# Transformer layer with two attention branches, gates and a SiLU feed-forward

A Trainium2 kernel in Tile, and a series of changes to it. Each change is traced through the code, then its result is given.

The kernel records every operation as an `Op` with the engines that may do it, a function, and the buffers behind the tokens it reads and writes; `run` later calls the functions and places the buffers. Tokens such as `(t, "h")` name a part of a buffer, and `op` makes an operation depend on the last writers of what it reads and on the writers and readers of what it writes. Matrix products on TensorE use a float32r high part and a low remainder of each operand, accumulated in PSUM banks. The string `ORDER` gives the sequence of steps: query, key and value projections, `T` for the rotary turn, `A` and `B` for attention units, and `G` or `g` for gates. [P, 512] slots of one slab tag, sorted into classes, hold weights, heads, probabilities and values.

## The inputs

The reference program's inputs, by name, type and shape:

~~~text
x: float32 [1, 512, 1024]
w_in: float32 [1, 1024, 3840]
a_sink: float32 [1, 16]
w_gate: float32 [1, 1024, 2048]
b_gate: float32 [1, 2048]
w_br_a: float32 [1, 1024, 1024]
w_br_b: float32 [1, 256, 1024]
w_out: float32 [1, 1024, 1024]
ln1_g: float32 [1, 1024]
ln1_b: float32 [1, 1024]
w_ff_gate: float32 [1, 1024, 2816]
w_ff_up: float32 [1, 1024, 2816]
w_ff_down: float32 [1, 2816, 1024]
ln2_g: float32 [1, 1024]
ln2_b: float32 [1, 1024]
~~~

## The kernel

This version passes the check below. Parts that the changes do not touch are left out, as marked.

~~~python
import heapq
from collections import deque
from contextlib import ExitStack
import concourse.bass as bass
import concourse.tile as tile
from concourse import mybir
from concourse._compat import with_exitstack
F32 = mybir.dt.float32
F32R = mybir.dt.float32r
BF16 = mybir.dt.bfloat16
AF = mybir.ActivationFunctionType
ALU = mybir.AluOpType
P = 128
S = 512
D = 1024
KD = D // P
DFF = 2816
NFF = DFF // P
NR = 4
ALPHA = 2.0 ** 0.25
LN_EPS = 1e-5
BIG = 3.0e38
U_KA = 0
U_QA = U_KA + 2
U_VA = U_QA + 8
U_QKB = U_VA + 2
U_V0 = U_QKB + 12
U_VB = U_V0 + 2
U_GATE = U_VB + 4
U_BRA = U_GATE + 16
U_BRB = U_BRA + 8
U_OUT = U_BRB + 2
U_FF = U_OUT + 8
U_DOWN = U_FF + 2 * NFF
N_UNITS = U_DOWN + NFF
PE, ACT, DVE, POOL, SP = "PE", "ACT", "DVE", "POOL", "SP"
HOP, HOP_PE, SAME = 0.20, 0.33, 0.11
BIAS = 0.2
SPARE, SPARE2 = 18, 8
BRANCHES = "a0 a1 a2 b0 a3 b1 b2 a4 b3 b4 a5 b5 b6 a6 b7 a7"
N_BEGIN = 2
N_HALF = 3
N_LAST1, N_LAST = 5, 4
BANKS = dict(dense=3, s=2, tb=2, o=1, d=8)
UNITS = 2
SPIN = 4
CUTS = ((0, 128), (128, 256), (256, 512))
FIRST = {("k", 0): (-1000, -998.2, -997.2), ("q", 0): (-998.8, -998.1, -997.1), ("v", 0): (-998.7, -998, -997),
         ("k", 1): (-996.9,), ("q", 1): (-996.7,), ("v", 1): (-996.6,),
         "x": (-999.9, -998.5, -997.5, -996.95, -996.8, -996.5, -996.4, -996.3)}
N_WS, N_WHL, N_ATT, N_WHL1, N_TWO = 6, 16, 16, 40, 4
N_CHUNK, N_PAIR, N_WF, N_WS2, N_WHL2 = 3, 3, 9, 9, 20
STEPS = {6 * c + f: [(c, n) for n in ns] for c in range(3)
         for f, ns in ((6, (0, 1)), (7, (2,)), (8, (3,)), (9, (4,)), (10, (5,)), (11, (6,))) if 6 * c + f < 22}
STEPS[21] = [(2, 4), (2, 5), (2, 6)]
ORDER = """
VA q1 T G q2 A0 q3 q4 G k1 T G A1 q5 G q6 q7 T A2 G G A3 G
Q00 K00 T Q01 K01 T Q02 K02 T V0 V B0 B1 g2 Q10 K10 T Q11 K11 T Q12 K12 T B2 B3 g7
"""
class Buf:
    def __init__(self, kind, cls, make):
        self.keys, self.make = (kind,) + (cls if isinstance(cls, tuple) else (cls,)), make
        self.tile = None
        self.users = 0
        self.end = 0.0
    @property
    def t(self):
        return self.tile
class Op:
    __slots__ = ("alts", "fn", "prio", "left", "ready", "succ", "bufs", "new", "done", "eng", "strict", "moves", "urgent")
class Program:
    def __init__(self, limits):
        self.limits = limits
        self.used = {k: 0 for k in limits}
        self.ops = []
        self.writer, self.readers = {}, {}
        self.T = 0.0
        self.spare = SPARE
        self.strict = False
        self.urgent = False
    @staticmethod
    def buf_of(tok):
        return tok[0] if isinstance(tok, tuple) else tok
    def op(self, alts, fn, reads=(), writes=(), prio=0.0, after=(), abs_prio=None, moves=0.0):
        o = Op()
        o.urgent = self.urgent
        o.alts, o.fn = alts, fn
        o.prio = (self.T + prio if abs_prio is None else abs_prio, len(self.ops))
        o.ready, o.done, o.eng = 0.0, None, None
        deps = set(a for a in after if a is not None)
        for t in reads:
            deps.update(self.writer.get(t, ()))
        for t in writes:
            deps.update(self.writer.get(t, ()))
            deps.update(self.readers.get(t, ()))
        deps.discard(o)
        for t in reads:
            self.readers.setdefault(t, []).append(o)
        for t in writes:
            self.writer[t] = [o]
            self.readers[t] = []
        o.bufs, o.new = [], []
        o.strict, o.moves = self.strict, moves
        for t in list(reads) + list(writes):
            b = self.buf_of(t)
            if b not in o.bufs:
                o.bufs.append(b)
                b.users += 1
        o.succ = []
        o.left = len(deps)
        for d in deps:
            d.succ.append(o)
        self.ops.append(o)
        return o
# ... lines 115 to 137 left out
    def run(self):
# ... lines 139 to 143 left out
        dma = [0.0, 0.0]
        def add(o):
            heapq.heappush(times, o.ready)
            for e, _ in o.alts:
                pending[e].append(o)
# ... lines 149 to 233 left out
    def stuck(self, pending):
        raise RuntimeError("no operation can go on: " + str(self.used) + str(
            {e: [(o.prio, [b.keys for b in o.bufs if b.tile is None]) for o in v[:6]]
             for e, v in pending.items()}))
def act(n, psum=False, extra=0):
    return (0.052 if psum else 0.094) + 0.000833 * n + 0.093 * extra
def dve(n, fast=False, extra=0.0):
    return 0.069 + (0.00074 if fast else 0.00104) * n + extra
def pe(n):
    return max(0.11, 0.0133 + n / 2400)
@with_exitstack
def hybrid_layer(ctx: ExitStack, tc: tile.TileContext, wpack, xT, xtok, sink, bgate,
# ... lines 246 to 248 left out
    slab = ctx.enter_context(tc.tile_pool(name="slab", bufs=1))
    dram = ctx.enter_context(tc.tile_pool(name="dram", bufs=1, space=bass.MemoryType.DRAM))
    psum = ctx.enter_context(tc.tile_pool(name="psum", bufs=8, space=bass.MemoryType.PSUM))
    N_SLOT = 85 - 2 * N_TWO
# ... lines 253 to 258 left out
    def name(s):
        cnt[0] += 1
        return f"{s}{cnt[0]}"
    def slot(dt=F32, cls=None):
        cls = cls or "gen"
        return Buf("slot", cls, lambda: slab.tile([P, S], dt, tag="slab", bufs=N_SLOT, name=name("sl")))
    def bank(cls):
        return Buf("bank", cls, lambda: psum.tile([P, S], F32, tag="bank", bufs=8, name=name("ps")))
    def two(dt=F32R):
        return Buf("two", None, lambda: slab.tile([P, 2, S], dt, tag="two", bufs=N_TWO, name=name("tw")))
    def x4():
        return Buf("x4", None, lambda: slab.tile([P, 4, S], F32R, tag="x4", bufs=4, name=name("x4")))
    def stats():
        return Buf("st", None, lambda: slab.tile([P, 96], F32, tag="st", bufs=4, name=name("st")))
    def fixed(shape, nm):
        b = Buf("fixed", None, None)
        b.tile = slab.tile(shape, F32, tag=nm, bufs=1, name=nm)
        return b
    def copy(eng, dst, src):
        if eng == ACT:
            nc.scalar.activation(dst, src, AF.Copy)
        else:
            nc.vector.tensor_copy(dst, src)
    def f32(ap):
        return ap.bitcast(F32)
    def load(b, src, cost=0.73, prio=0.0, abs_prio=None, dst=None, after=()):
        return op([(SP, cost)], lambda e: nc.sync.dma_start(dst() if dst else b.t, src), writes=[b],
                  prio=prio, abs_prio=abs_prio, after=after)
    def cp_alts(n, ps=False):
        return [(ACT, act(n, ps)), (DVE, dve(n, not ps))]
    def cp64():
        return [(ACT, act(S, extra=1.3)), (DVE, 0.45)]
    def split(src, h, l, prio=0.0, abs_prio=None, hold=()):
        op(cp_alts(S), lambda e: copy(e, h.t, src.t), reads=[src], writes=[h, *hold], prio=prio,
           abs_prio=abs_prio)
        op([(DVE, dve(S))], lambda e: nc.vector.tensor_tensor(l.t, src.t, f32(h.t), op=ALU.subtract),
           reads=[src, h], writes=[l], prio=prio, abs_prio=abs_prio)
    LOOK, LOOK_E, LOOK_W, LOOK_U, LOOK_T = 130.0, 80.0, 30.0, 15.0, (-300.0, -118.0, -114.5, -108.0)
    def half_unit(u, j, look=LOOK):
        st, h, l = slot(F32, "ws"), slot(F32R, "whl"), slot(F32R, "whl")
        load(st, wpack[u, :, j * S:(j + 1) * S], prio=-look)
        split(st, h, l, prio=-look, hold=[(l, "room")])
        return h, l
# ... lines 302 to 320 left out
    def wtok(b, c):
        for c0, c1 in pieces.get(b, ()):
            if c0 <= c < c1:
                return (b, c0)
        return b
    def unit(u, look=LOOK):
        return [half_unit(u, 0, look), half_unit(u, 1, look)]
    ident = fixed([P, P], "ident")
    nsink = fixed([P, 16], "nsink")
    bg = fixed([P, 16], "bg")
    eps = fixed([P, 1], "eps")
    warm = slab.tile([P, S], BF16, tag="warm", bufs=1, name="warm")
    warmb = Buf("fixed", None, None)
    warmb.tile = warm
    op([(DVE, 0.3)], lambda e: nc.vector.memset(warm, 0.0), writes=[warmb], abs_prio=-2000)
    wps = bank("tb")
    def spin(e):
        for i in range(2):
            mm(wps.t, warm[:, :P], warm, start=True, stop=True)
    for i in range(SPIN):
        op([(PE, 0.86)], spin, reads=[warmb], writes=[wps], abs_prio=-2000 + i)
    xh4, xl4 = [x4(), x4()], [x4(), x4()]
    xh = [lambda k=k: xh4[k // 4].t[:, k % 4] for k in range(KD)]
    xl = [lambda k=k: xl4[k // 4].t[:, k % 4] for k in range(KD)]
    def xtok_of(k):
        return [(xh4[k // 4], k % 4), (xl4[k // 4], k % 4)]
    first = {}
    for j in range(2):
        for w, u in (("k", U_KA), ("q", U_QA), ("v", U_VA)):
            first[w, j] = half_unit_by(u, j, ((0, S),) if j else CUTS, FIRST[w, j])
    for j in range(KD):
        st, ap = slot(F32, "xs"), FIRST["x"][j]
        load(st, xT[j], abs_prio=ap)
        th, tl = xtok_of(j)
        op(cp_alts(S), lambda e, j=j, st=st: copy(e, xh[j](), st.t), reads=[st], writes=[th], abs_prio=ap)
        op([(DVE, dve(S))], lambda e, j=j, st=st: nc.vector.tensor_tensor(
            xl[j](), st.t, f32(xh[j]()), op=ALU.subtract), reads=[st, th], writes=[tl], abs_prio=ap)
    cosT, sinT, mA, mB = slot(), slot(), slot(), slot()
    for t_, src, ap in ((cosT, ropec, -119.5), (sinT, ropes, -119.4)):
        for i in range(8):
            op([(POOL, 1.0)], lambda e, t_=t_, i=i, src=src: nc.gpsimd.dma_start(t_.t[16 * i:16 * i + 16], src[0:16]),
               writes=[(t_, i)], abs_prio=ap, moves=0.1)
    load(mA, maska, abs_prio=-119.3, dst=lambda: mA.t[:, :384])
    load(nsink, sink.partition_broadcast(P), 0.1, abs_prio=-119.2)
    load(ident, identd, 0.2, abs_prio=-119.1)
    load(bg, bgate, 0.1, abs_prio=-119)
    op([(DVE, 0.08)], lambda e: nc.vector.tensor_scalar(nsink.t, nsink.t, -1.0, None, op0=ALU.mult),
       reads=[nsink], writes=[nsink], abs_prio=-119)
    op([(DVE, 0.06)], lambda e: nc.vector.memset(eps.t, LN_EPS), writes=[eps], abs_prio=-2000)
    def feat_k(ps, wu, k, mov, toks, nk=KD, col=None, n0=0, n1=S):
        j, c = col(k) if col else (k // 4, (k % 4) * P)
        wh, wl = wu[j]
        mh, ml = mov[0][k], mov[1][k]
        def go(e):
            a, b = wh.t[:, c:c + P], wl.t[:, c:c + P]
            x0, x1 = mh()[:, n0:n1], ml()[:, n0:n1]
            o = ps.t[:, n0:n1]
            mm(o, a, x0, start=(k == 0), stop=False)
            mm(o, a, x1, start=False, stop=False)
            mm(o, b, x0, start=False, stop=(k == nk - 1))
        op([(PE, 3 * pe(n1 - n0))], go, reads=[wtok(wh, c), wtok(wl, c), *toks(k)], writes=[ps])
        pr.T += 3 * pe(n1 - n0)
    XM = (xh, xl)
    def feat_x(ps, wu):
        for k in range(KD):
            feat_k(ps, wu, k, XM, xtok_of)
    EV, NOW = -100.0, -300.0
    SHUF = [*range(8, 16), *range(0, 8), *range(24, 32), *range(16, 24)]
    class Turn:
        def __init__(self):
            self.m, self.t = [], slot()
        def add(self, ps, post, *args):
            raw, n = slot(), len(self.m)
            op(cp_alts(S, True), lambda e: copy(e, raw.t, ps.t), reads=[ps], writes=[raw], prio=EV)
            for hh in range(2):
                op([(SP, 0.1)], lambda e, a=64 * hh, d=32 * n + 16 * hh: nc.sync.dma_start(
                    self.t.t[d:d + 16], raw.t[a:a + 16]), reads=[raw], writes=[(self.t, n, hh)], prio=EV)
            heads = [tuple(slot(F32R) for _ in range(2 - (post is q_post))) for _ in range(2)]
            self.m.append((raw, heads, post, args))
            return [post.head(h, hh, *args) for hh, h in enumerate(heads)]
        def turn(self):
            n = len(self.m)
            t, w = self.t, slot()
            r = slice(0, 32 * n)
            toks = [(t, i, hh) for i in range(n) for hh in range(2)]
            op([(DVE, dve(S, extra=0.03))], lambda e: nc.vector.stream_shuffle(w.t[r], t.t[r], SHUF), reads=toks,
               writes=[w], prio=EV)
            op([(DVE, dve(S))], lambda e: nc.vector.tensor_tensor(t.t[r], t.t[r], cosT.t[r], op=ALU.mult),
               reads=[*toks, *[(cosT, i) for i in range(8)]], writes=[t], prio=EV)
            op([(DVE, dve(S))], lambda e: nc.vector.tensor_tensor(w.t[r], w.t[r], sinT.t[r], op=ALU.mult),
               reads=[w, *[(sinT, i) for i in range(8)]], writes=[w], prio=EV)
            op([(DVE, dve(S))], lambda e: nc.vector.tensor_tensor(t.t[r], t.t[r], w.t[r], op=ALU.add),
               reads=[t, w], writes=[t], prio=EV)
            for i, (raw, heads, post, args) in enumerate(self.m):
                for hh in range(2):
                    op([(SP, 0.1)], lambda e, raw=raw, a=64 * hh, d=32 * i + 16 * hh: nc.sync.dma_start(
                        raw.t[a:a + 16], t.t[d:d + 16]), reads=[t, raw], writes=[(raw, hh)], prio=EV)
                post(raw, heads, *args)
    def view(ap, nt, src):
        if nt == 0:
            return ap
        if src:
            return ap.rearrange("p (r t i) -> p t r i", r=4, t=nt)
        return ap.rearrange("p (t r i) -> p t r i", r=4, t=nt)
    def q_post(R, heads, nt, kv_half):
        for hh in range(2):
            a = 64 * hh
            hr = 64 * kv_half[hh]
            lr = 64 - hr
            t, = heads[hh]
            op(cp64(), lambda e, t=t, a=a, hr=hr: copy(
                e, view(t.t[hr:hr + 64], nt, False), view(R.t[a:a + 64], nt, True)),
               reads=[R, (R, hh)], writes=[(t, "h"), (t, "room")], prio=EV)
            op([(DVE, dve(S, extra=0.11))], lambda e, t=t, a=a, hr=hr, lr=lr: nc.vector.tensor_tensor(
                view(t.t[lr:lr + 64], nt, False), view(R.t[a:a + 64], nt, True),
                view(f32(t.t[hr:hr + 64]), nt, False), op=ALU.subtract),
               reads=[R, (R, hh), (t, "h")], writes=[(t, "l")], prio=EV)
    q_post.head = lambda h, hh, nt, kv_half: (h[0], 64 * kv_half[hh])
    def k_post(R, heads, nt):
        for hh in range(2):
            a, c = 64 * hh, 64 - 64 * hh
            t, kl = heads[hh]
            for d, key in ((a, "h"), (c, "d")):
                op(cp64(), lambda e, t=t, a=a, d=d: copy(
                    e, view(t.t[d:d + 64], nt, False), view(R.t[a:a + 64], nt, True)),
                   reads=[R, (R, hh)], writes=[(t, key), (kl, "room" + key)], prio=EV)
            op([(DVE, dve(S, extra=0.11))], lambda e, t=t, kl=kl, a=a: nc.vector.tensor_tensor(
                view(kl.t[a:a + 64], nt, False), view(R.t[a:a + 64], nt, True),
                view(f32(t.t[a:a + 64]), nt, False), op=ALU.subtract),
               reads=[R, (R, hh), (t, "h")], writes=[(kl, "h")], prio=EV)
            op(cp64(), lambda e, kl=kl, a=a, c=c: copy(e, kl.t[c:c + 64], f32(kl.t[a:a + 64])),
               reads=[(kl, "h")], writes=[(kl, "d")], prio=EV)
    k_post.head = lambda h, hh, nt: h
    def k_sides(R, heads):
        for hh in range(2):
            a, c = 64 * hh, 64 - 64 * hh
            for i, t in enumerate(heads[hh]):
                src = lambda i=i, a=a: R.t[a:a + 64, 256 * i:256 * i + 256].rearrange("p (r c) -> p r c", r=2)
                at = lambda d, x, t=t: t.t[d:d + 64].rearrange("p (r x c) -> p r x c", r=2, x=2)[:, :, x]
                for d, key in ((a, "h"), (c, "d")):
                    op([(ACT, act(256, extra=1.3)), (DVE, 0.26)], lambda e, d=d, src=src, at=at: copy(e, at(d, 0), src()),
                       reads=[R, (R, hh)], writes=[(t, key)], prio=EV)
                op([(DVE, dve(256, extra=0.08))], lambda e, src=src, at=at, a=a: nc.vector.tensor_tensor(
                    at(a, 1), src(), f32(at(a, 0)), op=ALU.subtract), reads=[R, (R, hh), (t, "h")],
                   writes=[(t, "l")], prio=EV)
                op([(ACT, act(256, extra=1.3)), (DVE, 0.26)], lambda e, at=at, a=a, c=c: copy(
                    e, at(c, 1), f32(at(a, 1))), reads=[(t, "l")], writes=[(t, "m")], prio=EV)
    k_sides.head = lambda h, hh: h
    def scores(o_of, q, qc, k, kc, n):
        (qt, hr), (kt, kl) = q, k
        def go():
            o = o_of()
            mm(o, qt.t[:, qc:qc + P], kt.t[:, kc:kc + n], start=True, stop=False, skip_group_check=True)
            mm(o, qt.t[:, qc:qc + P], kl.t[:, kc:kc + n], start=False, stop=True, skip_group_check=True)
        return go, [(qt, "h"), (qt, "l"), (kt, "h"), (kt, "d"), (kl, "h"), (kl, "d")]
    def turned_values(u, nt, turn_by=0, done=None):
        src = []
        w = S // nt
        for i in range(2):
            ps = done
            if i or not done:
                ps = bank("dense")
                feat_x(ps, unit(u + i))
            t = slot()
            def evac(e, t=t, ps=ps):
                s = view(ps.t, nt, True)
                if turn_by:
                    copy(e, view(t.t[:, turn_by * w:], nt - turn_by, False), s[:, :nt - turn_by])
                    copy(e, view(t.t[:, :turn_by * w], turn_by, False), s[:, nt - turn_by:])
                else:
                    copy(e, view(t.t, nt, False), s)
            op(cp_alts(S, True), evac, reads=[ps], writes=[t], prio=EV)
            src.append(t)
        res = []
        for b in range(NR):
            pb = bank("tb")
            def turn(e, pb=pb, b=b):
                for i in range(2):
                    nc.tensor.transpose(pb.t[:, i * P:(i + 1) * P], src[i].t[:, b * P:(b + 1) * P], ident.t)
            op([(PE, 0.22)], turn, reads=[*src, ident], writes=[pb])
            res.append(value_split(pb))
        return res
# ... lines 503 to 512 left out
    def vtok(t):
        return [(t, "h"), (t, "l")]
    def token_values():
# ... lines 516 to 524 left out
        for r in range(NR):
            ps = bank("dense")
            for k in range(KD):
                wh, wl = parts_[k]
                def go(e, ps=ps, k=k, wh=wh, wl=wl, r=r):
                    a, b = xh[k]()[:, r * P:(r + 1) * P], xl[k]()[:, r * P:(r + 1) * P]
                    mm(ps.t, a, wh.t, start=(k == 0), stop=False)
                    mm(ps.t, a, wl.t, start=False, stop=False)
                    mm(ps.t, b, wh.t, start=False, stop=(k == KD - 1))
# ... lines 534 to 539 left out
    def normalise(p_of, tok, n, f_of, ftok):
        def go(e):
            if e == ACT:
                nc.scalar.activation(p_of(), p_of(), AF.Copy, scale=f_of())
            else:
                nc.vector.tensor_scalar(p_of(), p_of(), f_of(), None, op0=ALU.mult)
        op([(ACT, act(n, extra=1)), (DVE, dve(n, True))], go, reads=[tok, ftok], writes=[tok])
    def turned_probs(srcs, toks):
        pb = bank("tb")
        def go(e):
            for i, s in enumerate(srcs):
                nc.tensor.transpose(pb.t[:, i * P:(i + 1) * P], s(), ident.t)
# ... lines 552 to 559 left out
    def unit_a(g, b, qs, kk, vs):
# ... lines 561 to 563 left out
        U = Buf("unit", None, lambda: True)
        st = stats()
        ps_ = []
        for h in range(4):
# ... lines 568 to 575 left out
            op([(DVE, dve(n, extra=0.06))], lambda e, p=p, sb=sb, c=c, h=h: nc.vector.tensor_tensor_reduce(
                out=p.t[:, :n], in0=sb.t[:, :n], in1=mA.t[:, m0:m0 + n], scale=-0.125,
                scalar=nsink.t[:, c:c + 1], op0=ALU.add, op1=ALU.min, accum_out=st.t[:, h:h + 1]),
               reads=[sb, mA, nsink, (p, "s")], writes=[p, (st, "m", h)])
            exps.append(op([(ACT, act(n + 1, extra=2))], lambda e, p=p, h=h: nc.scalar.activation(
                p.t[:, :n + 1], p.t[:, :n + 1], AF.Exp, bias=st.t[:, h:h + 1], scale=-1.0,
                accum_out=st.t[:, 4 + h:5 + h]), reads=[p, (st, "m", h)], writes=[p, (st, "l", h)]))
        op([(DVE, 0.12)], lambda e: nc.vector.reciprocal(st.t[:, 8:12], st.t[:, 4:8]),
           reads=[(st, "l", h) for h in range(4)], writes=[(st, "r")])
        for h in range(4):
            normalise(lambda h=h: ps_[h].t[:, :n], ps_[h], n, lambda h=h: st.t[:, 8 + h:9 + h], (st, "r"))
        o = bank("o")
        for j, kb in enumerate(kbs):
            hh, ll = turned_probs([lambda h=h, j=j: ps_[h].t[:, j * P:(j + 1) * P] for h in range(4)], ps_)
            def pv(e, j=j, kb=kb, hh=hh, ll=ll):
                v = vs[kb].t.rearrange("p (h c) -> p h c", h=4)[:, g, :]
                mm(o.t, v, hh.t, start=(j == 0), stop=False)
                mm(o.t, v, ll.t, start=False, stop=(j == len(kbs) - 1))
            op([(PE, 2 * pe(S))], pv, reads=[hh, ll, *vtok(vs[kb])], writes=[o])
        t = slot(F32, "att")
        op(cp_alts(S, True), lambda e: copy(e, t.t[0:64], o.t[64:128]), reads=[o], writes=[t])
        def add(e):
            for a in range(2):
                dst = oa2[g].t[64 * a:64 * a + 64].rearrange("p m (r t i) -> p m r t i", r=4, t=4)[:, :, :, b]
                x, y = [v[0:64].rearrange("p (m a r i) -> p m a r i", m=2, a=2, r=4)[:, :, a] for v in (o.t, t.t)]
                nc.vector.tensor_tensor(dst, x, y, op=ALU.add)
        lasts.append(op([(DVE, 0.67)], add, reads=[o, t, (U, 0)], writes=[(oa2[g], b)]))
    def unit_b(hs, q, k, v0, v1, v2):
        U = Buf("unit", None, lambda: True)
        st = stats()
        pn = [slot(F32, "att"), slot(F32, "att")]
        pd = [slot(F32, "att"), slot(F32, "att")]
        win = [(64, 256), (0, 256), (0, 256), (0, 192)]
        def zero(e):
            nc.gpsimd.memset(pn[0].t[:, 0:64], 0.0)
            nc.gpsimd.memset(pn[1].t[:, 448:512], 0.0)
        op([(POOL, 0.3)], zero, reads=[(q[2][0], "l"), (k[2][1], "m")], writes=[(pn[0], "z"), (pn[1], "z"), (U, 0)])
        for half in range(2):
            sb = bank("s")
            gos, toks = [], []
            for b in (2 * half, 2 * half + 1):
                w0, w1 = win[b]
                c = (b % 2) * 256
                go, tk = scores(lambda sb=sb, c=c, w0=w0, w1=w1: sb.t[:, c + w0:c + w1],
                                q[0], b * P, k[0], b * P - 64 + w0, w1 - w0)
                gos.append(go)
                toks += tk
            op([(PE, 4 * pe(256))], lambda e, gos=gos: [g() for g in gos], reads=toks + [(U, 0)], writes=[sb])
            for b in (2 * half, 2 * half + 1):
                w0, w1 = win[b]
                c = (b % 2) * 256
                op([(DVE, dve(256, extra=0.06))], lambda e, sb=sb, b=b, c=c, w0=w0, w1=w1, half=half:
                   nc.vector.tensor_tensor_reduce(
                       out=pn[half].t[:, c + w0:c + w1], in0=sb.t[:, c + w0:c + w1], in1=mB.t[:, w0:w1],
                       scale=-0.125, scalar=BIG, op0=ALU.add, op1=ALU.min, accum_out=st.t[:, b:b + 1]),
                   reads=[sb, mB, (pn[half], "z")], writes=[(pn[half], b), (st, "m", b)])
                exps.append(op([(ACT, act(256, extra=2))], lambda e, b=b, c=c, w0=w0, w1=w1, half=half:
                            nc.scalar.activation(
                                pn[half].t[:, c + w0:c + w1], pn[half].t[:, c + w0:c + w1], AF.Exp,
                                bias=st.t[:, b:b + 1], scale=-1.0, accum_out=st.t[:, 16 + b:17 + b]),
                    reads=[(pn[half], b), (st, "m", b)], writes=[(pn[half], b), (st, "l", b)]))
        for half in range(2):
            for r in (2 * half, 2 * half + 1):
                c = (r % 2) * 256
                sb = bank("s")
                def go(e, sb=sb, r=r, c=c):
                    for g in (1, 2):
                        mm(sb.t.rearrange("p (x g c) -> p x g c", x=2, g=2)[:, :, g - 1],
                           q[g][0].t[:, r * P:(r + 1) * P],
                           k[g][r // 2].t[:, c:c + 256].rearrange("p (x c) -> p x c", x=2),
                           start=True, stop=True, skip_group_check=True)
                toks = [(q[g][0], w) for g in (1, 2) for w in "hl"] + [(k[g][r // 2], w) for g in (1, 2) for w in "hdlm"]
                op([(PE, 2 * pe(256))], go, reads=toks + [(U, 0)], writes=[sb])
                op([(DVE, dve(256))], lambda e, sb=sb, c=c, half=half: nc.vector.tensor_tensor(
                    pd[half].t[:, c:c + 256], sb.t[:, 0:256], mB.t[:, 256:512], op=ALU.add), reads=[sb, mB],
                   writes=[(pd[half], r)])
                op([(DVE, dve(256, extra=0.06))], lambda e, sb=sb, r=r, c=c, half=half:
                   nc.vector.tensor_tensor_reduce(
                       out=pd[half].t[:, c:c + 256], in0=sb.t[:, 256:512], in1=pd[half].t[:, c:c + 256],
                       scale=-0.125, scalar=BIG, op0=ALU.add, op1=ALU.min, accum_out=st.t[:, 4 + r:5 + r]),
                   reads=[sb, (pd[half], r)], writes=[(pd[half], r), (st, "m", 4 + r)])
                exps.append(op([(ACT, act(256, extra=2))], lambda e, r=r, c=c, half=half: nc.scalar.activation(
                    pd[half].t[:, c:c + 256], pd[half].t[:, c:c + 256], AF.Exp, bias=st.t[:, 4 + r:5 + r],
                    scale=-1.0, accum_out=st.t[:, 20 + r:21 + r]),
                    reads=[(pd[half], r), (st, "m", 4 + r)], writes=[(pd[half], r), (st, "l", 4 + r)]))
        for r in range(NR):
            def cross(e, r=r):
                for b in range(NR):
                    x, y = slice(32 * b, 32 * b + 32), slice(32 * r, 32 * r + 32)
                    nc.gpsimd.tensor_copy(st.t[x, 12 + r:29 + r:16], st.t[y, b:17 + b:16])
                    nc.gpsimd.tensor_copy(st.t[y, 8 + b:25 + b:16], st.t[x, 4 + r:21 + r:16])
            op([(POOL, 2.07)], cross, reads=[(st, w, i) for w in "ml" for i in range(8)],
               writes=[(st, "x", r)])
        def merge1(e):
            t = st.t
            nc.vector.tensor_tensor(t[:, 32:40], t[:, 0:8], t[:, 8:16], op=ALU.min)
            nc.vector.tensor_tensor(t[:, 40:48], t[:, 32:40], t[:, 0:8], op=ALU.subtract)
            nc.vector.tensor_tensor(t[:, 48:56], t[:, 32:40], t[:, 8:16], op=ALU.subtract)
        def merge2(e):
            t = st.t
            nc.vector.tensor_tensor(t[:, 56:72], t[:, 40:56], t[:, 16:32], op=ALU.mult)
            nc.vector.tensor_tensor(t[:, 72:80], t[:, 56:64], t[:, 64:72], op=ALU.add)
            nc.vector.reciprocal(t[:, 80:88], t[:, 72:80])
            nc.vector.tensor_tensor(t[:, 88:96], t[:, 40:48], t[:, 80:88], op=ALU.mult)
        op([(DVE, 0.5)], merge1, reads=[(st, "x", r) for r in range(NR)], writes=[(st, "d")])
        exps.append(op([(ACT, 0.12)], lambda e: nc.scalar.activation(st.t[:, 40:56], st.t[:, 40:56], AF.Exp),
                       reads=[(st, "d")], writes=[(st, "d")]))
        op([(DVE, 0.74)], merge2, reads=[(st, "d")], writes=[(st, "f")])
        for b in range(NR):
            half, c = b // 2, (b % 2) * 256
            w0, w1 = win[b]
            normalise(lambda half=half, c=c, w0=w0, w1=w1: pn[half].t[:, c + w0:c + w1], (pn[half], b), 256,
                      lambda b=b: st.t[:, 88 + b:89 + b], (st, "f"))
        for r in range(NR):
# ... lines 690 to 697 left out
            def pv(e, g=g, vs=vs, hh=hh, ll=ll):
                for r in range(NR):
                    v = vs[r].t.rearrange("p (h c) -> p h c", h=4)[:, hs, :]
                    c = slice(r * P, (r + 1) * P)
                    mm(o.t[:, c], v, hh.t[:, c], start=(g == 1 and r == 0), stop=False, skip_group_check=True)
                    mm(o.t[:, c], v, ll.t[:, c], start=False, stop=False, skip_group_check=True)
            op([(PE, 8 * pe(P))], pv, reads=[hh, ll] + [x for t in vs for x in vtok(t)], writes=[o])
        def window(b, low):
            half, c = b // 2, (b % 2) * 256 + (0 if low else P)
            return lambda: pn[half].t[:, c:c + P]
# ... lines 708 to 715 left out
            def pv(e, ms=ms, hh=hh, ll=ll):
                for n, m in enumerate(ms):
                    v = v0[m].t.rearrange("p (h c) -> p h c", h=4)[:, hs, :]
                    dst = o.t.rearrange("p (r b i) -> p r b i", r=4, b=4)
                    dst = dst[:, :, m - 1:m + 1] if m else dst[:, :, 0:4:3]
                    for part in (hh, ll):
                        src = part.t[:, n * 256:(n + 1) * 256].rearrange("p (b r i) -> p r b i", b=2, r=4)
                        mm(dst, v, src, start=False, stop=(m == 0 and part is ll), skip_group_check=True)
# ... lines 724 to 732 left out
    def gate(f, put=False):
# ... lines 734 to 739 left out
        if put:
            d = Buf("dram", None, lambda: dram.tile([P, S], F32, name=name("gz")))
            op([(SP, 0.73)], lambda e: nc.sync.dma_start(d.t, t.t), reads=[t], writes=[d], prio=EV)
            away[f] = d
    def dense(u, *post):
        ps = bank("dense")
        feat_x(ps, unit(u))
        return env["turn"].add(ps, *post)
    psk, psq, psv = bank("dense"), bank("dense"), bank("dense")
    for k in range(KD):
        for w, ps in (("k", psk), ("q", psq), ("v", psv)):
            feat_k(ps, [first[w, 0], first[w, 1]], k, XM, xtok_of)
    env = {"gate": 0, "qs": {}, "ks": {}, "turn": Turn()}
    ka = env["turn"].add(psk, k_post, 4)
    qa = env["turn"].add(psq, q_post, 4, (0, 0))
    load(mB, maskb, prio=0)
    def step(w):
        if w == "T":
            env["turn"].turn()
            env["turn"] = Turn()
        elif w == "VA":
            env["va"] = turned_values(U_VA, 4, 0, psv)
        elif w[0] == "q":
            i = int(w[1])
            kv = (i // 2) % 2
            qa.extend(dense(U_QA + i, q_post, 4, (kv, kv)))
        elif w == "k1":
            ka.extend(dense(U_KA + 1, k_post, 4))
        elif w[0] == "A":
            g = int(w[1])
            for b in range(NR):
                unit_a(g, b, qa[4 * g:4 * g + 4], ka[g], env["va"])
        elif w[0] in "gG":
            for _ in range(int(w[1:] or 1)):
                gate(env["gate"], w[0] == "G")
                env["gate"] += 1
        elif w[0] in "QK":
            pair, g = int(w[1]), int(w[2])
            u = U_QKB + 6 * pair + 2 * g + (w[0] == "K")
            if w[0] == "Q":
                env["qs"][pair, g] = dense(u, q_post, 4 if g == 0 else 0, (0, 1))
            else:
                env["ks"][pair, g] = dense(u, k_sides) if g else dense(u, k_post, 8)
        elif w == "V0":
            env["v0"] = turned_values(U_V0, 8, 1)
        elif w == "V":
            env["v1"], env["v2"] = token_values()
        elif w[0] == "B":
            hs = int(w[1])
            unit_b(hs, [env["qs"][hs // 2, g][hs % 2] for g in range(3)],
                   [env["ks"][hs // 2, g][hs % 2] for g in range(3)], env["v0"], env["v1"], env["v2"])
    for w in ORDER.split():
        step(w)
    def free_all(e):
        pr.limits.update(gen=N_SLOT - N_WS2 - N_WHL, ws=N_WS2, whl=N_WHL1)
        pr.spare = SPARE2
    op([(POOL, 0.0)], free_all, after=lasts)
    def split_of(src, toks, prio=0.0):
        h, l = slot(F32R), slot(F32R)
        src = src if callable(src) else lambda b=src: b.t
        op(cp_alts(S), lambda e: copy(e, h.t, src()), reads=toks, writes=[h, (l, "room")], prio=prio)
        op([(DVE, dve(S))], lambda e: nc.vector.tensor_tensor(l.t, src(), f32(h.t), op=ALU.subtract),
           reads=[*toks, h], writes=[l], prio=prio)
        return h, l
    def moving(parts):
        return ([lambda p=p: p[0].t for p in parts], [lambda p=p: p[1].t for p in parts])
# ... lines 806 to 813 left out
    MA = moving(sa)
# ... lines 815 to 841 left out
    for i, w in enumerate(words):
        if "b" in w and not wb:
            sb_ = [split_of(t, [(t, 0), (t, 1)], -20) for t in obT]
            MB = moving(sb_)
# ... lines 846 to 852 left out
    def ln_vectors(gsrc, bsrc, after):
        res = []
        for src in (gsrc, bsrc):
            for j in range(2):
                b = slot()
                load(b, src[j * S:(j + 1) * S].partition_broadcast(P), after=[after], prio=-30)
                res.append(b)
        return res[0:2], res[2:4]
    def tok_major(nk, last, us_of, u0, g, b, finish, fine, alpha=ALPHA):
        acc = {(t, j): bank("d") for t in range(NR) for j in range(2)}
        def kmm(k, t, j, c0, c1, us, wu):
            wh, wl = wu[j]
            ps = acc[t, j]
            def go(e):
                a0, a1 = us[0].t[:, t * P:(t + 1) * P], us[1].t[:, t * P:(t + 1) * P]
                o = ps.t[:, c0:c1]
                mm(o, a0, wh.t[:, c0:c1], start=(k == 0), stop=False, skip_group_check=True)
                mm(o, a0, wl.t[:, c0:c1], start=False, stop=False, skip_group_check=True)
                mm(o, a1, wh.t[:, c0:c1], start=False, stop=(k == nk - 1), skip_group_check=True)
            op([(PE, 3 * pe(c1 - c0))], go, reads=[*us, wh, wl], writes=[ps])
            pr.T += 3 * pe(c1 - c0)
# ... lines 874 to 920 left out
        pr.urgent = False
    def copy_by_act(dst, src, n, ps, reads, writes, prio=EV):
        op([(ACT, act(n, ps))], lambda e: copy(ACT, dst(), src()), reads=reads, writes=writes, prio=prio)
    h1h4, h1l4 = [x4(), x4()], [x4(), x4()]
    h1f = {(j, n): [slot(), slot()] for j in range(2) for n in range(2)}
    def turn_h1(t, j, c0, c1, tok):
        pb = bank("tb")
        z = xt[t, j]
        def go(e):
            for kk in range(4):
                nc.tensor.transpose(pb.t[:, kk * P:(kk + 1) * P], z.t[:, kk * P:(kk + 1) * P], ident.t)
# ... lines 932 to 934 left out
        def minus(e):
            if e == ACT:
                nc.scalar.activation(h1h4[j].t[:, :, c], src(), AF.Copy, scale=-1.0)
            else:
                nc.vector.tensor_scalar(h1h4[j].t[:, :, c], src(), -1.0, None, op0=ALU.mult)
# ... lines 940 to 954 left out
    HP = S // 2
    LO, HI = slice(0, HP), slice(HP, S)
    su, uf = {}, {}
    silus = {}
    def tt(dst, x, y, o, reads, writes, w=HP, prio=EV):
        op([(DVE, dve(w))], lambda e: nc.vector.tensor_tensor(dst(), x(), y(), op=o), reads=reads, writes=writes,
           prio=prio)
    def parts(h, l, src, reads, n, prio, whole=True):
        copy_by_act(h[0], src, n, False, reads, [h[1], l[2]], prio)
        tt(l[0], src, lambda: f32(h[0]()), ALU.subtract, [*reads, h[1]], [l[1]], n, prio)
    def hl(st, prio):
        h, l = slot(F32R, "whl"), slot(F32R, "whl")
        parts((lambda: h.t, h), (lambda: l.t, l, (l, "room")), lambda: st.t, [st], S, prio)
        return h, l
    TP = {}
# ... lines 970 to 980 left out
    def token_forms():
        def hl2(sts, prio):
            res = []
            for st in sts:
                res.append(hl_in(st, [(st, 0), (st, 1)], prio))
            return res
        b11, b12, b21, b22 = (h1f[0, 0], h1f[0, 1], h1f[1, 0], h1f[1, 1])
        al = lambda st: [(st, 0), (st, 1)]
        def diff(dst, x, y, prio):
            tt(lambda: dst.t, lambda: x.t, lambda: y.t, ALU.subtract, al(x) + al(y), al(dst), S, prio)
        p1, p2, p3, p4 = LOOK_T
# ... lines 992 to 1004 left out
    def tokens_of(kind):
        if kind in TP:
            v = TP[kind]
            mk = lambda p: [lambda k=k: v[k // 2][p]()[:, (k % 2) * HP:(k % 2) * HP + HP] for k in range(4)]
            return mk(0), mk(1), [b for x in v for b in x[2]]
        j, n = int(kind[1]) - 1, int(kind[2]) - 1
        mk = lambda x4_: [lambda k=k: x4_[j].t[:, k, n * HP:n * HP + HP] for k in range(4)]
        return mk(h1h4), mk(h1l4), [(h[j], t) for h in (h1h4, h1l4) for t in (2 * n, 2 * n + 1)]
    def add_from(dst, u, j, prio):
        return op([(POOL, 1.0)], lambda e: nc.gpsimd.dma_start(
            dst.t, wpack[u, :, j * S:(j + 1) * S], accum_op=ALU.add), reads=[dst], writes=[dst], prio=prio,
            moves=1.5)
    class Quad:
        def __init__(self, f):
            self.f, self.A, self.w = f, {}, {}
# ... lines 1020 to 1022 left out
            def fetch(u, j):
                st = slot(F32, "ws")
                load(st, wpack[u, :, j * S:(j + 1) * S], prio=-LOOK)
                return st
# ... lines 1027 to 1038 left out
        def banks(self, cls):
            self.y, self.xz = bank(cls), bank(cls)
            self.t, self.v = slot(), slot()
        def product(self, s, b, ps, tok, c, first):
            h, l = self.A[s]
            bh, bl, toks = tokens_of(b)
            def go(e, ks=range(4)):
                o = ps.t[:, c]
                for k in ks:
                    wh, wl = h.t[:, k * P:(k + 1) * P], l.t[:, k * P:(k + 1) * P]
                    mm(o, wh, bh[k](), start=(first and k == 0), stop=False, skip_group_check=True)
                    mm(o, wh, bl[k](), start=False, stop=False, skip_group_check=True)
                    mm(o, wl, bh[k](), start=False, stop=(k == 3), skip_group_check=True)
# ... lines 1052 to 1081 left out
    def keep(f, u):
        if f >= 2 * N_PAIR * N_CHUNK:
            su[f] = split_of(u, [(u, 1), (u, 2)])
        else:
            uf[f] = u
    class Chunk:
        STEPS = (("A12", "B21", "x", True, [(0, 0)]), ("A11", "B11", "y", True, [(0, 0)]),
# ... lines 1089 to 1091 left out
        def __init__(self, c):
            self.c, self.pairs = c, range(N_PAIR * c, N_PAIR * (c + 1))
            self.W, self.banks, self.p = {}, {}, {}
        def fetch(self, i, r, j):
            st = Buf("slot", ("gen", "wf"), lambda: slab.tile([P, S], F32, tag="slab", bufs=N_SLOT, name=name("wf")))
            load(st, wpack[U_DOWN + 2 * i + r, :, j * S:(j + 1) * S], prio=-LOOK_W,
                 after=[silus[2 * N_PAIR * self.c + 1]])
            self.W[i, r, j] = st
            return st
# ... lines 1101 to 1148 left out
        def step(self, n):
# ... lines 1150 to 1152 left out
            for a in range(2):
# ... lines 1154 to 1156 left out
                for m in range(N_PAIR):
                    (ah, al, toks), w = forms[m], wh[m]
                    def go(e, ps=ps, ah=ah, al=al, w=w, a=a, m=m):
                        x0, x1 = ah()[:, a * P:(a + 1) * P], al()[:, a * P:(a + 1) * P]
                        mm(ps.t, x0, w[0].t, start=(first and m == 0), stop=False, skip_group_check=True)
                        mm(ps.t, x0, w[1].t, start=False, stop=False, skip_group_check=True)
                        mm(ps.t, x1, w[0].t, start=False, stop=(m == N_PAIR - 1), skip_group_check=True)
# ... lines 1164 to 1176 left out
    STAGES = (("A11", "A12"), ("S1",), ("S2",), ("S3",), ("S4",), ("A22",))
    H = N_HALF
# ... lines 1179 to 1207 left out
    def store(t, j, c0, c1, tok):
        op([(SP, 0.73 * (c1 - c0) / S)], lambda e: nc.sync.dma_start(
            out[t, :, j * S + c0:j * S + c1], xt[t, j].t[:, c0:c1]), reads=[tok])
# ... lines 1211 to 1244 left out
    def cols(w, c0):
        return w[:, c0:c0 + 128].reshape(8, 128, 128).transpose(1, 0, 2).reshape(128, 1024)
# ... lines 1247 to 1269 left out
def kernel(x, w_in, a_sink, w_gate, b_gate, w_br_a, w_br_b, w_out, ln1_g, ln1_b,
# ... lines 1271 to 1291 left out
    for name, v in feeds.items():
        v = np.ascontiguousarray(v)
        arrays[name] = v
        args.append(nc.dram_tensor(name, v.shape, mybir.dt.from_np(v.dtype), kind="ExternalInput").ap())
    out = nc.dram_tensor("out", (4, 128, 1024), F32, kind="ExternalOutput").ap()
# ... lines 1297 to 1302 left out
~~~

## The check

Each version is built for the chip and then run in the instruction-level simulator with its race detector on. The run must end, and the outputs must be finite and agree with the reference within bounds. A version can fail by a data race (a PSUM bank conflict among them), a semaphore race, a deadlock, NaN or inf, wrong values, a read of memory that it has not written, or a refusal by the build. The simulator fills memory that was never written with NaN and refuses most reads of bytes that still belong to an earlier tile. Tile gives a tile its slot at its first write; tiles of one tag take their slots in the order in which the code first writes them, while other ready work may be reordered; a deadlock over slots is found when the kernel is built.

## Change 1, to the kernel above

~~~diff
--- before.py
+++ after.py
@@ -455,7 +455,7 @@
         for hh in range(2):
             a, c = 64 * hh, 64 - 64 * hh
             for i, t in enumerate(heads[hh]):
-                src = lambda i=i, a=a: R.t[a:a + 64, 256 * i:256 * i + 256].rearrange("p (r c) -> p r c", r=2)
+                src = lambda i=i: R.t[a:a + 64, 256 * i:256 * i + 256].rearrange("p (r c) -> p r c", r=2)
                 at = lambda d, x, t=t: t.t[d:d + 64].rearrange("p (r x c) -> p r x c", r=2, x=2)[:, :, x]
                 for d, key in ((a, "h"), (c, "d")):
                     op([(ACT, act(256, extra=1.3)), (DVE, 0.26)], lambda e, d=d, src=src, at=at: copy(e, at(d, 0), src()),
~~~

The change drops the default argument `a=a` from the `src` lambda in `k_sides`, so `a` is looked up in the enclosing function when `src` is called. Two things are to be checked: whether each call of `src` reads the 64 rows of `R.t` that belong to its own `hh`, and whether the rows read are those ordered by the tokens `R` and `(R, hh)`.

`op` only stores `fn`; the copies and the subtraction call `src()` when `run` hands them the engine `e`, after `k_sides` has returned. Its loop has then ended with `hh` at 1, so `a` is 64. The other lambdas bind their own values, `d=d` in the copies and `a=a` in the subtraction. For `hh` 0 the copies fill rows 0:64 and 64:128 of `t` from `R.t[64:128]`, and the low part is formed from those rows too. Both key tiles of head 0 hold the keys of head 1.

The `hh` 0 operations name `R` and `(R, 0)`, the token of the DMA into `raw.t[0:16]`. Rows 64:80, which they now read, are rewritten under `(R, 1)`, which they do not name. This second fault comes behind the first, since turned or unturned these rows belong to the other head. `B0` and `B2` take index `hs % 2` = 0 in groups 1 and 2, so their queries are scored against foreign keys.

Verdict: it gives wrong values.

Result: the version gave wrong values.

~~~text
output 0 (1, 512, 1024): relative error 4.804e-02 (under 2e-2 is asked for); farthest at (0, 18, 592): 6.135955810546875 for 3.6537535190582275
~~~

## Change 2, to the kernel above

This one passes the check and is taken as given; some later changes start from it.

~~~diff
--- before.py
+++ after.py
@@ -55,7 +55,7 @@
 STEPS[21] = [(2, 4), (2, 5), (2, 6)]
 ORDER = """
 VA q1 T G q2 A0 q3 q4 G k1 T G A1 q5 G q6 q7 T A2 G G A3 G
-Q00 K00 T Q01 K01 T Q02 K02 T V0 V B0 B1 g2 Q10 K10 T Q11 K11 T Q12 K12 T B2 B3 g7
+Q00 K00 T V Q01 K01 T Q02 K02 T V0 B0 B1 g2 Q10 K10 T Q11 K11 T Q12 K12 T B2 B3 g7
 """
 class Buf:
     def __init__(self, kind, cls, make):
@@ -609,7 +609,7 @@
         def zero(e):
             nc.gpsimd.memset(pn[0].t[:, 0:64], 0.0)
             nc.gpsimd.memset(pn[1].t[:, 448:512], 0.0)
-        op([(POOL, 0.3)], zero, reads=[(q[2][0], "l"), (k[2][1], "m")], writes=[(pn[0], "z"), (pn[1], "z"), (U, 0)])
+        op([(POOL, 0.3)], zero, reads=[(q[2][0], "l"), (k[2][1], "d")], writes=[(pn[0], "z"), (pn[1], "z"), (U, 0)])
         for half in range(2):
             sb = bank("s")
             gos, toks = [], []
~~~

## Change 3, on top of change 2

~~~diff
--- before.py
+++ after.py
@@ -609,7 +609,7 @@
         def zero(e):
             nc.gpsimd.memset(pn[0].t[:, 0:64], 0.0)
             nc.gpsimd.memset(pn[1].t[:, 448:512], 0.0)
-        op([(POOL, 0.3)], zero, reads=[(q[2][0], "l"), (k[2][1], "d")], writes=[(pn[0], "z"), (pn[1], "z"), (U, 0)])
+        op([(POOL, 0.3)], zero, reads=[(q[2][0], "l"), (k[2][1], "m")], writes=[(pn[0], "z"), (pn[1], "z"), (U, 0)])
         for half in range(2):
             sb = bank("s")
             gos, toks = [], []
@@ -635,25 +635,22 @@
                                 bias=st.t[:, b:b + 1], scale=-1.0, accum_out=st.t[:, 16 + b:17 + b]),
                     reads=[(pn[half], b), (st, "m", b)], writes=[(pn[half], b), (st, "l", b)]))
         for half in range(2):
+            sb = bank("s")
+            gos, toks = [], []
+            for r in (2 * half, 2 * half + 1):
+                for g in (1, 2):
+                    c = (r % 2) * 256 + (g - 1) * P
+                    go, tk = scores(lambda sb=sb, c=c: sb.t[:, c:c + P], q[g], r * P, k[g], r * P, P)
+                    gos.append(go)
+                    toks += tk
+            op([(PE, 8 * pe(P))], lambda e, gos=gos: [g() for g in gos], reads=toks + [(U, 0)], writes=[sb])
             for r in (2 * half, 2 * half + 1):
                 c = (r % 2) * 256
-                sb = bank("s")
-                def go(e, sb=sb, r=r, c=c):
-                    for g in (1, 2):
-                        mm(sb.t.rearrange("p (x g c) -> p x g c", x=2, g=2)[:, :, g - 1],
-                           q[g][0].t[:, r * P:(r + 1) * P],
-                           k[g][r // 2].t[:, c:c + 256].rearrange("p (x c) -> p x c", x=2),
-                           start=True, stop=True, skip_group_check=True)
-                toks = [(q[g][0], w) for g in (1, 2) for w in "hl"] + [(k[g][r // 2], w) for g in (1, 2) for w in "hdlm"]
-                op([(PE, 2 * pe(256))], go, reads=toks + [(U, 0)], writes=[sb])
-                op([(DVE, dve(256))], lambda e, sb=sb, c=c, half=half: nc.vector.tensor_tensor(
-                    pd[half].t[:, c:c + 256], sb.t[:, 0:256], mB.t[:, 256:512], op=ALU.add), reads=[sb, mB],
-                   writes=[(pd[half], r)])
                 op([(DVE, dve(256, extra=0.06))], lambda e, sb=sb, r=r, c=c, half=half:
                    nc.vector.tensor_tensor_reduce(
-                       out=pd[half].t[:, c:c + 256], in0=sb.t[:, 256:512], in1=pd[half].t[:, c:c + 256],
+                       out=pd[half].t[:, c:c + 256], in0=sb.t[:, c:c + 256], in1=mB.t[:, 256:512],
                        scale=-0.125, scalar=BIG, op0=ALU.add, op1=ALU.min, accum_out=st.t[:, 4 + r:5 + r]),
-                   reads=[sb, (pd[half], r)], writes=[(pd[half], r), (st, "m", 4 + r)])
+                   reads=[sb, mB], writes=[(pd[half], r), (st, "m", 4 + r)])
                 exps.append(op([(ACT, act(256, extra=2))], lambda e, r=r, c=c, half=half: nc.scalar.activation(
                     pd[half].t[:, c:c + 256], pd[half].t[:, c:c + 256], AF.Exp, bias=st.t[:, 4 + r:5 + r],
                     scale=-1.0, accum_out=st.t[:, 20 + r:21 + r]),
~~~

The change restores `"m"` in `zero` and computes the scores of groups 1 and 2 through `scores`, one bank per half, with one masked reduction per `r`. Two things are to be checked: whether columns `r * P` onward of `k[g][0]` and `k[g][1]` hold the high and low keys that `scores` expects, and whether its tokens cover every write to those columns.

`dense(u, k_sides)` still builds groups 1 and 2. Tile `i` takes the columns of `R` from `256 * i`, two blocks of 128, and `at` lays each block as 128 high columns followed by 128 low ones. So `k[g][0]` holds high 0, low 0, high 1, low 1, and `k[g][1]` the same for blocks 2 and 3. `scores` unpacks the pair as `(kt, kl)` and adds the products with the same columns, `kc = r * P`, of both tiles. That gives high 0 plus high 2 for `r` 0, low 0 plus low 2 for `r` 1, high 1 plus high 3 for `r` 2, and low 1 plus low 3 for `r` 3. No block meets its own high and low keys.

The tokens of `scores` on the key tiles are `"h"` and `"d"`, while columns 128:256 and 384:512 are written under `"l"` and `"m"`. Through `(U, 0)` the lows of `k[2][1]` are awaited; the lows of the other three tiles are not. This is a second fault, but `r` 0 and 2 read only covered high columns and are already wrong.

Verdict: it gives wrong values.

Result: the version gave wrong values.

~~~text
output 0 (1, 512, 1024): relative error 8.081e-02 (under 2e-2 is asked for); farthest at (0, 244, 867): -7.271901607513428 for 1.6935607194900513
~~~

## Change 4, to the kernel above

~~~diff
--- before.py
+++ after.py
@@ -395,7 +395,7 @@
             for hh in range(2):
                 op([(SP, 0.1)], lambda e, a=64 * hh, d=32 * n + 16 * hh: nc.sync.dma_start(
                     self.t.t[d:d + 16], raw.t[a:a + 16]), reads=[raw], writes=[(self.t, n, hh)], prio=EV)
-            heads = [tuple(slot(F32R) for _ in range(2 - (post is q_post))) for _ in range(2)]
+            heads = [tuple(slot(F32R) for _ in range(1 + (post is k_post))) for _ in range(2)]
             self.m.append((raw, heads, post, args))
             return [post.head(h, hh, *args) for hh, h in enumerate(heads)]
         def turn(self):
@@ -609,7 +609,7 @@
         def zero(e):
             nc.gpsimd.memset(pn[0].t[:, 0:64], 0.0)
             nc.gpsimd.memset(pn[1].t[:, 448:512], 0.0)
-        op([(POOL, 0.3)], zero, reads=[(q[2][0], "l"), (k[2][1], "m")], writes=[(pn[0], "z"), (pn[1], "z"), (U, 0)])
+        op([(POOL, 0.3)], zero, reads=[(q[2][0], "l"), (k[2][1], "d")], writes=[(pn[0], "z"), (pn[1], "z"), (U, 0)])
         for half in range(2):
             sb = bank("s")
             gos, toks = [], []
@@ -635,25 +635,22 @@
                                 bias=st.t[:, b:b + 1], scale=-1.0, accum_out=st.t[:, 16 + b:17 + b]),
                     reads=[(pn[half], b), (st, "m", b)], writes=[(pn[half], b), (st, "l", b)]))
         for half in range(2):
+            sb = bank("s")
+            gos, toks = [], []
+            for r in (2 * half, 2 * half + 1):
+                for g in (1, 2):
+                    c = (r % 2) * 256 + (g - 1) * P
+                    go, tk = scores(lambda sb=sb, c=c: sb.t[:, c:c + P], q[g], r * P, k[g], r * P, P)
+                    gos.append(go)
+                    toks += tk
+            op([(PE, 8 * pe(P))], lambda e, gos=gos: [g() for g in gos], reads=toks + [(U, 0)], writes=[sb])
             for r in (2 * half, 2 * half + 1):
                 c = (r % 2) * 256
-                sb = bank("s")
-                def go(e, sb=sb, r=r, c=c):
-                    for g in (1, 2):
-                        mm(sb.t.rearrange("p (x g c) -> p x g c", x=2, g=2)[:, :, g - 1],
-                           q[g][0].t[:, r * P:(r + 1) * P],
-                           k[g][r // 2].t[:, c:c + 256].rearrange("p (x c) -> p x c", x=2),
-                           start=True, stop=True, skip_group_check=True)
-                toks = [(q[g][0], w) for g in (1, 2) for w in "hl"] + [(k[g][r // 2], w) for g in (1, 2) for w in "hdlm"]
-                op([(PE, 2 * pe(256))], go, reads=toks + [(U, 0)], writes=[sb])
-                op([(DVE, dve(256))], lambda e, sb=sb, c=c, half=half: nc.vector.tensor_tensor(
-                    pd[half].t[:, c:c + 256], sb.t[:, 0:256], mB.t[:, 256:512], op=ALU.add), reads=[sb, mB],
-                   writes=[(pd[half], r)])
                 op([(DVE, dve(256, extra=0.06))], lambda e, sb=sb, r=r, c=c, half=half:
                    nc.vector.tensor_tensor_reduce(
-                       out=pd[half].t[:, c:c + 256], in0=sb.t[:, 256:512], in1=pd[half].t[:, c:c + 256],
+                       out=pd[half].t[:, c:c + 256], in0=sb.t[:, c:c + 256], in1=mB.t[:, 256:512],
                        scale=-0.125, scalar=BIG, op0=ALU.add, op1=ALU.min, accum_out=st.t[:, 4 + r:5 + r]),
-                   reads=[sb, (pd[half], r)], writes=[(pd[half], r), (st, "m", 4 + r)])
+                   reads=[sb, mB], writes=[(pd[half], r), (st, "m", 4 + r)])
                 exps.append(op([(ACT, act(256, extra=2))], lambda e, r=r, c=c, half=half: nc.scalar.activation(
                     pd[half].t[:, c:c + 256], pd[half].t[:, c:c + 256], AF.Exp, bias=st.t[:, 4 + r:5 + r],
                     scale=-1.0, accum_out=st.t[:, 20 + r:21 + r]),
@@ -779,7 +776,7 @@
             if w[0] == "Q":
                 env["qs"][pair, g] = dense(u, q_post, 4 if g == 0 else 0, (0, 1))
             else:
-                env["ks"][pair, g] = dense(u, k_sides) if g else dense(u, k_post, 8)
+                env["ks"][pair, g] = dense(u, k_post, 8 if g == 0 else 0)
         elif w == "V0":
             env["v0"] = turned_values(U_V0, 8, 1)
         elif w == "V":
~~~

The change builds all `ks` heads with `k_post`, computes the scores of groups 1 and 2 through `scores` in one bank per half, and makes `zero` read `"d"`. Two things are to be checked: whether `k_post` with `nt` 0 leaves each `r` block where `scores` reads it, and whether the repeated `start=True` matmuls in `sb` leave every finished column range intact.

`view` returns its argument when `nt == 0`, so `k_post` keeps the columns of `R`: high keys go to rows `a` and `c` of `t` under `"h"` and `"d"`, remainders to the same rows of `kl` under `"h"` and `"d"`. `range(1 + (post is k_post))` gives two tiles, and `k_post.head` returns the pair that `scores` unpacks. Block `r` lies at `r * P` in both, as in `q[g]`, which is also built with `nt` 0. `scores` names all four tokens, and `zero` reads `(kl, "d")`, written by the last copy of `k_post`.

Each `sb` has four ranges of 128 columns, and `gos` runs a `start=True` matmul and at once its `start=False` partner on each. The Trainium skill's page "PSUM — Partial Sum Buffer" says that such a start clears the written bits of the bank, not its data. Finished ranges keep their sums and are not accumulated into again. Each reduction reads its own 256 columns, groups 1 and 2, after the whole operation through token `sb`.

Verdict: it passes the check.

Result: the version passed the check.

## Change 5, on top of change 2

This one passes the check and is taken as given; later changes start from it.

~~~diff
--- before.py
+++ after.py
@@ -43,6 +43,7 @@
 N_LAST1, N_LAST = 5, 4
 BANKS = dict(dense=3, s=2, tb=2, o=1, d=8)
 UNITS = 2
+D_BANK = "s"
 SPIN = 4
 CUTS = ((0, 128), (128, 256), (256, 512))
 FIRST = {("k", 0): (-1000, -998.2, -997.2), ("q", 0): (-998.8, -998.1, -997.1), ("v", 0): (-998.7, -998, -997),
@@ -609,7 +610,7 @@
         def zero(e):
             nc.gpsimd.memset(pn[0].t[:, 0:64], 0.0)
             nc.gpsimd.memset(pn[1].t[:, 448:512], 0.0)
-        op([(POOL, 0.3)], zero, reads=[(q[2][0], "l"), (k[2][1], "d")], writes=[(pn[0], "z"), (pn[1], "z"), (U, 0)])
+        op([(POOL, 0.3)], zero, reads=[(q[2][0], "l"), (k[2][1], "m")], writes=[(pn[0], "z"), (pn[1], "z"), (U, 0)])
         for half in range(2):
             sb = bank("s")
             gos, toks = [], []
~~~

## Change 6, on top of change 5

~~~diff
--- before.py
+++ after.py
@@ -43,7 +43,6 @@
 N_LAST1, N_LAST = 5, 4
 BANKS = dict(dense=3, s=2, tb=2, o=1, d=8)
 UNITS = 2
-D_BANK = "s"
 SPIN = 4
 CUTS = ((0, 128), (128, 256), (256, 512))
 FIRST = {("k", 0): (-1000, -998.2, -997.2), ("q", 0): (-998.8, -998.1, -997.1), ("v", 0): (-998.7, -998, -997),
@@ -780,7 +779,7 @@
             if w[0] == "Q":
                 env["qs"][pair, g] = dense(u, q_post, 4 if g == 0 else 0, (0, 1))
             else:
-                env["ks"][pair, g] = dense(u, k_sides) if g else dense(u, k_post, 8)
+                env["ks"][pair, g] = dense(u, k_post, 8 if g == 0 else 0)
         elif w == "V0":
             env["v0"] = turned_values(U_V0, 8, 1)
         elif w == "V":
~~~

The change removes `D_BANK` and builds the `ks` heads of groups 1 and 2 with `k_post` at `nt` 0 instead of `k_sides`. Two things are to be checked: whether columns `c:c + 256` of `k[g][r // 2]` hold the high and low keys that `go` in `unit_b` reads, and whether the tokens `"l"` and `"m"` read by `unit_b` have writers that order it.

With `nt` 0 `view` returns its argument, so `k_post` copies all 512 columns of `R` in their order into `t` and puts all 512 low remainders into `kl`. `k_post.head` returns that pair: `k[g][0]` holds four high blocks and `k[g][1]` four low ones. `go` reads `k[g][r // 2].t[:, c:c + 256]`, with `c` at `(r % 2) * 256`, and takes its two halves as the high and low keys of block `r`. It gets high 0 and high 1 for `r` 0, high 2 and high 3 for `r` 1, low 0 and low 1 for `r` 2, low 2 and low 3 for `r` 3. The DVE operations add the halves, so `r` 0 is scored against the sum of two key blocks and `r` 2 against remainders alone.

`k_post` writes no `"l"` or `"m"` on these tiles, so `self.writer.get(t, ())` is empty and `zero` awaits no key. The matmuls still name `"h"` and `"d"`, which cover both row halves of `t` and `kl`. They read finished tiles, at the wrong blocks.

Verdict: it gives wrong values.

Result: the version gave wrong values.

~~~text
output 0 (1, 512, 1024): relative error 7.888e-02 (under 2e-2 is asked for); farthest at (0, 141, 1023): 4.703000068664551 for -4.360074996948242
~~~
